# A change to a kernel

A Trainium2 kernel in Tile. Each change is traced through the code before it is run; then its result is given, and at the end why.

## The inputs

From the reference program:

~~~python
D_MODEL = 2048
BATCH = 1
SEQ = 256
DEPTH = 1
HEAD_DIM = 128
ATTN_GROUPS = ((128, 1), (512, 4), (2048, 16))
HEADS_PER_GROUP = 4
N_ATTN_HEADS = HEADS_PER_GROUP * len(ATTN_GROUPS)
ATTN_WIDTH = N_ATTN_HEADS * HEAD_DIM
ATTN_OUT_WIDTH = HEADS_PER_GROUP * HEAD_DIM
ROPE_THETA = 10000.0
POOL_WINDOWS = (2, 4, 8, 16)
POOL_GROUP_DIM = D_MODEL // 8
POOL_WIDTH = len(POOL_WINDOWS) * POOL_GROUP_DIM
N_MEM = 256
MEM_HEADS = 4
MEM_HEAD_DIM = D_MODEL // 8
MEM_WIDTH = MEM_HEADS * MEM_HEAD_DIM
N_BRANCHES = 3
IN_COLS = POOL_WIDTH + 3 * ATTN_WIDTH + MEM_WIDTH + N_BRANCHES * D_MODEL
D_FF = 5632
EPS = 1e-6
NEG = -1e30
kernel_name = "hybrid_gated_pool_dilated_mem_encoder"
_drawn_inputs = setup_inputs
def setup_inputs(seed: int = 0) -> dict:
    key = jax.random.key(seed)
    ks = iter(jax.random.split(key, 32))
    L = DEPTH
    def w(shape, fan_in):
        return jax.random.normal(next(ks), shape, jnp.float32) * fan_in ** -0.5
    def gain(shape):
        return 1.0 + 0.02 * jax.random.normal(next(ks), shape, jnp.float32)
    return {
        "x": jax.random.normal(next(ks), (BATCH, SEQ, D_MODEL), jnp.float32),
        "mem": jax.random.normal(next(ks), (BATCH, N_MEM, D_MODEL), jnp.float32),
        "positions": jnp.broadcast_to(jnp.arange(SEQ, dtype=jnp.int32), (BATCH, SEQ)),
        "ffn1_norm": gain((L, D_MODEL)),
        "ffn1_w_gate": w((L, D_MODEL, D_FF), D_MODEL),
        "ffn1_w_up": w((L, D_MODEL, D_FF), D_MODEL),
        "ffn1_w_down": w((L, D_FF, D_MODEL), D_FF),
        "mix_norm": gain((L, D_MODEL)),
        "w_in": w((L, D_MODEL, IN_COLS), D_MODEL),
        "b_gate": 0.01 * jax.random.normal(next(ks), (L, N_BRANCHES * D_MODEL), jnp.float32),
        "pool_w": w((L, len(POOL_WINDOWS), POOL_GROUP_DIM, POOL_GROUP_DIM), POOL_GROUP_DIM),
        "pool_scale": gain((L, POOL_WIDTH)),
        "mem_norm": gain((L, D_MODEL)),
        "w_mem_kv": w((L, D_MODEL, 2 * MEM_WIDTH), D_MODEL),
        "w_up_pool": w((L, POOL_WIDTH, D_MODEL), POOL_WIDTH),
        "w_up_attn": w((L, ATTN_OUT_WIDTH, D_MODEL), ATTN_OUT_WIDTH),
        "w_up_mem": w((L, MEM_WIDTH, D_MODEL), MEM_WIDTH),
        "w_out": w((L, D_MODEL, D_MODEL), D_MODEL),
        "ffn2_norm": gain((L, D_MODEL)),
        "ffn2_w_gate": w((L, D_MODEL, D_FF), D_MODEL),
        "ffn2_w_up": w((L, D_MODEL, D_FF), D_MODEL),
        "ffn2_w_down": w((L, D_FF, D_MODEL), D_FF),
        "final_norm": gain((D_MODEL,)),
    }
def setup_inputs(seed=0):
    import zlib
    import numpy as np
    out = dict(_drawn_inputs(seed))
    spreads = {}
    factors = {'ffn1_norm': 6.409,
     'mix_norm': 5.801,
     'b_gate': 35.837,
     'pool_scale': 20.088,
     'mem_norm': 35.058,
     'ffn2_norm': 25.261,
     'final_norm': 21.102}
    for name, (base, spread) in spreads.items():
        noise = np.random.default_rng([zlib.crc32(name.encode()), seed]).standard_normal(out[name].shape)
        drawn = base * np.exp(spread * noise) if base else spread * noise
        out[name] = __import__('jax').numpy.asarray(drawn.astype(out[name].dtype))
    for name, factor in factors.items():
        out[name] = (out[name] * factor).astype(out[name].dtype)
    return out
~~~

## The kernel

This version passes the check below. Parts that the changes do not touch are left out, as marked.

~~~python
from contextlib import ExitStack
import numpy as np
import concourse.bass as bass
import concourse.tile as tile
from concourse import mybir
from concourse._compat import with_exitstack
F32 = mybir.dt.float32
F32R = mybir.dt.float32r
BF16 = mybir.dt.bfloat16
I32 = mybir.dt.int32
AF = mybir.ActivationFunctionType
ALU = mybir.AluOpType
AX = mybir.AxisListType
P = 128
S = 256
T = S // P
D = 2048
KB = D // P
DFF = 5632
CW = 512
NCH = D // CW
EPS = 1e-6
NEG = -1e30
HEADS = 4
GROUPS = ((128, 1), (512, 4), (2048, 16))
WINDOWS = (2, 4, 8, 16)
POOLW = 1024
ATTNW = 1536
MEMW = 1024
C_Q = POOLW
C_K = C_Q + ATTNW
C_V = C_K + ATTNW
C_M = C_V + ATTNW
C_G = C_M + MEMW
# ... lines 35 to 42 stand in the diff
        314159265358979323846264338327950288419716939937510582097494459230781640628620899,
        10 ** 80,
    )
    rest = 1 / (2 * pi)
    parts = []
    for bits in (14, 26, 38, 50, 62):
        n = int(rest * 2 ** bits)
        parts.append(float(n) / 2.0 ** bits)
        rest -= Fraction(n, 2 ** bits)
    return parts
@with_exitstack
def tile_encoder_layer(ctx: ExitStack, tc: tile.TileContext, a: dict, out: bass.AP):
    nc = tc.nc
    sb = ctx.enter_context(tc.tile_pool(name="sb", bufs=1))
    ps = ctx.enter_context(tc.tile_pool(name="ps", bufs=1, space=bass.MemoryType.PSUM))
    count = [0]
    def nm(s):
# ... lines 60 to 66 stand in the diff
        return sb.tile(shape, dtype, tag="tmp", bufs=4, name=nm(name))
    def half_tmp(shape, dtype, name):
# ... lines 69 to 78 stand in the diff
            nc.vector.tensor_sub(lo, src, hi.bitcast(F32))
# ... lines 80 to 102 stand in the diff
        later.extend((f, soon) for f in work)
    def pop(ticks):
        due = max([k + 1 for k, (_, soon) in enumerate(later) if soon], default=0)
        n = max(-(-due // ticks), -(-len(later) // SPREAD))
        for _ in range(min(n, len(later))):
            later.pop(0)[0]()
# ... lines 109 to 120 stand in the diff
            order += [[(kb + k, t) for t in range(T)] for k in range(4)]
        if last:
            tail = sum(order[-6:], [])
            order = order[:-6] + [[x for x in tail if x[1] == t] for t in range(T)]
        W = {}
# ... lines 126 to 165 stand in the diff
        def piece(i):
            for j in range(4):
                nc.vector.transpose(to[32 * j : 32 * j + 32, :, :, i], frm[32 * i : 32 * i + 32, :, :, j])
        return [lambda i=i: piece(i) for i in range(4)]
    def transposed(src, gain=None):
        L = lslot()
        pending.add(id(L))
        y = tmp([P, 4, S], "turned")
        def split_piece(half):
            r = slice(2 * half, 2 * half + 2)
            if gain is None:
                split(L[:, 0, r], L[:, 1, r], y[:, r])
            else:
                for j in range(2 * half, 2 * half + 2):
                    split(L[:, 0, j], L[:, 1, j], y[:, j], gain[:, j : j + 1])
            if half:
                pending.discard(id(L))
        queue(*turn_pieces(y, src))
# ... lines 184 to 190 stand in the diff
    def rstd_of(ssq, nt=T, r=None):
        if r is None:
            r = rstd_tile(nt)
        v, q = small([P, nt]), small([P, nt])
        nc.vector.reduce_sum(v, ssq, axis=AX.X)
        nc.vector.tensor_scalar(v, v, 1.0 / D, EPS, op0=ALU.mult, op1=ALU.add)
        nc.scalar.activation(q, v, AF.Sqrt)
        nc.vector.reciprocal(r, q)
        nc.vector.tensor_mul(q, r, r)
        nc.vector.tensor_mul(q, q, v)
        nc.vector.tensor_scalar(q, q, -0.5, 1.5, op0=ALU.mult, op1=ALU.add)
        nc.vector.tensor_mul(r, r, q)
        return r
    def late_rstd(ssq):
        r = rstd_tile()
        queue(lambda: rstd_of(ssq, r=r))
# ... lines 207 to 271 stand in the diff
        freq = tmp([P, H], "freq")
        pos_i = sb.tile([P, T], I32, name="pos_i")
        pos = small([P, T], "pos")
        work = slot([P, 14, T * H], F32, "angle")
        hi_r = slot([P, T * H], F32R, "hi_r")
        whole = slot([P, 10, T * H], F32, "whole")
# ... lines 278 to 284 stand in the diff
            nc.vector.tensor_copy(pos, pos_i)
            for t in range(T):
                nc.vector.tensor_scalar(ang[:, t * H : (t + 1) * H], freq, pos[:, t : t + 1], None, op0=ALU.mult)
            nc.vector.tensor_copy(hi_r, ang)
            nc.vector.tensor_copy(hi, hi_r.bitcast(F32))
            nc.vector.tensor_sub(lo, ang, hi)
            for i, part in enumerate(turn_parts()):
                nc.vector.tensor_scalar(work[:, i], lo, part, None, op0=ALU.mult)
                nc.vector.tensor_scalar(work[:, 5 + i], hi, part, None, op0=ALU.mult)
        def within(m):
            nc.vector.tensor_scalar(whole, prod, m, -m, op0=ALU.add, op1=ALU.add)
            nc.vector.tensor_sub(prod, prod, whole)
        def wrap(x):
            nc.vector.tensor_scalar(whole[:, 0], x, ROUND, -ROUND, op0=ALU.add, op1=ALU.add)
            nc.vector.tensor_sub(x, x, whole[:, 0])
        def total():
            nc.vector.tensor_add(acc, work[:, 4], work[:, 9])
            wrap(acc)
            for i in (3, 8, 2, 7, 1, 6, 0, 5):
                nc.vector.tensor_add(acc, acc, work[:, i])
                wrap(acc)
        def tables():
            quarter = ang
            nc.vector.tensor_scalar_add(quarter, acc, 0.25)
            wrap(quarter)
            scale = float(np.float32(2 * np.pi))
            for t in range(T):
                c, s = quarter[:, t * H : (t + 1) * H], acc[:, t * H : (t + 1) * H]
                nc.scalar.activation(rope[:, t, 0, :H], c, AF.Sin, scale=scale)
                nc.scalar.activation(rope[:, t, 0, H:], c, AF.Sin, scale=scale)
                nc.scalar.activation(rope[:, t, 1, :H], s, AF.Sin, scale=-scale)
                nc.scalar.activation(rope[:, t, 1, H:], s, AF.Sin, scale=scale)
        return [load, angles, lambda: within(ROUND_FAR), lambda: within(ROUND), total, tables]
    mem_lhs_in = []
    mem_rstd = []
    def mem_pieces():
        ssq = ssq_tile()
        def squares(t):
            mt = slot([P, D], F32, "mem")
            nc.sync.dma_start(out=mt, in_=a["mem"][t * P : (t + 1) * P, :])
            for n in range(NCH):
                sumsq(ssq, t, n, mt[:, n * CW : (n + 1) * CW])
            if t == T - 1:
                mem_rstd.append(rstd_of(ssq))
        def operand(n):
            L = lslot()
            for f in chunk_lhs(L, a["memT"], n, g_mem):
# ... lines 332 to 347 stand in the diff
        src = X[:, :, n * CW : (n + 1) * CW]
# ... lines 349 to 355 stand in the diff
    )
    rstd2 = late_rstd(ssq2)
    def scaled_copy(dst, acc, r):
        def copy(t):
            nc.scalar.activation(dst[:, t], acc[t], AF.Copy, scale=r[:, t : t + 1])
        queue(*(lambda t=t: copy(t) for t in range(T)), soon=True)
    def scaled_split(dst, acc, r):
        def part(t):
            split(dst[:, 0, t], dst[:, 1, t], acc[t], r[:, t : t + 1])
        queue(*(lambda t=t: part(t) for t in range(T)), soon=True)
    w_in = a["w_in"]
    mem_lhs = [lslot() for _ in range(2)]
    THREE = ((1, 0), (0, 0), (0, 1))
    def mem_head(qT, kT, v, h):
        state = {}
        def scores():
            b = bank([P, T, S])
# ... lines 373 to 381 left out
            scale = 256 ** -0.5
            nc.vector.reduce_max(mx, b, axis=AX.X)
            nc.vector.tensor_scalar(mx, mx, -scale, None, op0=ALU.mult)
            p = half_tmp([P, T, S], F32, "pm")
            for t in range(T):
                nc.scalar.activation(
                    p[:, t], b[:, t], AF.Exp, bias=mx[:, t : t + 1], scale=scale, accum_out=den[:, t : t + 1]
                )
            nc.vector.reciprocal(den, den)
            for t in range(T):
                nc.vector.tensor_scalar(p[:, t], p[:, t], den[:, t : t + 1], None, op0=ALU.mult)
            state["p"] = p
        def turn(i):
            if i == 0:
                state["y"] = half_tmp([P, 2, S], F32, "pmT")
                state["turn"] = turn_pieces(state["y"], state["p"])
            state["turn"][i]()
        def values(L):
            y = state["y"]
            pT = tmp([P, 2, 2, S], "pTs", F32R)
            split(pT[:, 0], pT[:, 1], y)
            b = bank([P, 2, S])
# ... lines 404 to 412 left out
            split(L[:, 0, j : j + 2], L[:, 1, j : j + 2], b)
        return scores, turn, values
    for n in range(2):
        acc = gemm(mem_lhs_in, a["w_mem_kv"], 0, n * CW)
        s = tmp([P, T, CW], "km")
        scaled_copy(s, acc, mem_rstd[0])
        kT = transposed(s)
        acc = gemm(mem_lhs_in, a["w_mem_kv"], 0, MEMW + n * CW)
        v = slot([P, 2, T, CW], F32R, "vm")
        scaled_split(v, acc, mem_rstd[0])
        acc = gemm(lhs_mix, w_in, 0, C_M + n * CW)
        s = tmp([P, T, CW], "qm")
        scaled_copy(s, acc, rstd2)
        qT = transposed(s)
        pending.add(id(mem_lhs[n]))
        heads = [mem_head(qT, kT, v, h) for h in range(2)]
        turns = [[lambda i=i, turn=turn: turn(i) for i in range(4)] for _, turn, _ in heads]
        values = [lambda values=values, n=n: values(mem_lhs[n]) for _, _, values in heads]
        queue(heads[0][0])
        queue(*turns[0])
        queue(heads[1][0], values[0])
        queue(*turns[1])
        queue(values[1])
        queue(lambda n=n: pending.discard(id(mem_lhs[n])))
    band = slot([P, 4, T, S], F32R, "band")
    band_f = slot([P, 4, T, S], F32, "band_f")
    nc.sync.dma_start(out=band_f, in_=a["band"])
    def convert_band(g):
        nc.scalar.activation(band[:, g : g + 2], band_f[:, g : g + 2], AF.Copy)
    queue(*(lambda g=g: convert_band(g) for g in (0, 2)))
    pool_lhs = [lslot(), lslot()]
    def pooling(n, u):
        inv = tmp([P, 2, S], "inv")
        nc.sync.dma_start(out=inv, in_=a["inv_count"][:, 2 * n : 2 * n + 2, :])
        pw_f = tmp([P, 4, S], "pool_w")
# ... lines 448 to 450 left out
        pw = lslot()
        split(pw[:, 0], pw[:, 1], pw_f)
        pooled = lslot()
        for g in range(2):
            b = bank([P, 2, S])
            for cb in range(2):
                c = (2 * g + cb) * P
                for kb in range(T):
                    for part in (1, 0):
                        nc.tensor.matmul(
                            b[:, cb], u[:, part, kb, c : c + P], band[:, 2 * n + g, kb],
                            start=kb == 0 and part == 1, stop=kb == T - 1 and part == 0,
                        )
            m = tmp([P, 2, S], "mean")
            nc.vector.tensor_mul(m, b, inv[:, g].unsqueeze(1).to_broadcast([P, 2, S]))
            r = slice(2 * g, 2 * g + 2)
            split(pooled[:, 0, r], pooled[:, 1, r], m)
        L = pool_lhs[n]
        for g in range(2):
            b = bank([P, 2, S])
            for db in range(2):
                for cb in range(2):
                    j = 2 * g + cb
                    c = slice(db * P, (db + 1) * P)
# ... lines 475 to 479 left out
            for db in range(2):
                j = 2 * g + db
                s = pool_scale[:, 4 * n + j : 4 * n + j + 1]
                split(L[:, 0, j], L[:, 1, j], b[:, db], s)
    for n in range(2):
        pending.add(id(pool_lhs[n]))
        acc = gemm(lhs_mix, w_in, 0, n * CW)
        u = slot([P, 2, T, CW], F32R, "u")
        scaled_split(u, acc, rstd2)
        queue(lambda n=n, u=u: pooling(n, u))
        queue(lambda n=n: pending.discard(id(pool_lhs[n])))
    merged = [slot([P, T, 2 * CW], F32, "merged") for _ in range(2)]
# ... lines 492 to 498 stand in the diff
        acc = gemm(lhs_mix, w_in, 0, C_G + i * D + n * CW)
        g = tmp([P, T, CW], "gate")
        def gate(t, acc=acc):
            nc.vector.scalar_tensor_tensor(
                g[:, t], acc[t], rstd2[:, t : t + 1], bg, op0=ALU.mult, op1=ALU.add
            )
            nc.scalar.activation(g[:, t], g[:, t], AF.Sigmoid)
        queue(*(lambda t=t: gate(t) for t in range(T)), soon=True)
        if beside is not None:
            queue(beside)
        y = gemm(lhs, w_up, 0, n * CW)
        m = merged_chunk(n)
        def merge(t):
            if first:
                nc.vector.tensor_mul(m[:, t], y[t], g[:, t])
            else:
                nc.vector.tensor_mul(g[:, t], y[t], g[:, t])
                nc.vector.tensor_add(m[:, t], m[:, t], g[:, t])
        queue(*(lambda t=t: merge(t) for t in range(T)), soon=True)
    for n in range(NCH):
        gated(0, n, pool_lhs, a["w_up_pool"], True)
    def scale_rope():
        for t in range(T):
            nc.vector.tensor_scalar(rope[:, t], rope[:, t], rstd2[:, t : t + 1], None, op0=ALU.mult)
    queue(scale_rope)
    qkT = [slot([P, 2, HEADS, S], F32, "qkT") for _ in GROUPS]
    v01 = slot([P, 2, T, CW], F32, "v01")
    values = [v01[:, 0], v01[:, 1], slot([P, T, CW], F32, "v2")]
    for g in range(3):
        for sel, c0 in enumerate((C_Q, C_K)):
            acc = gemm(lhs_mix, w_in, 0, c0 + g * CW)
            r = tmp([P, T, CW], "rot")
            s = tmp([P, T, CW], "swap")
            def rotate(t, acc=acc, r=r, s=s):
                src = acc[t].rearrange("p (h d) -> p h d", h=HEADS)
                rt = r[:, t].rearrange("p (h d) -> p h d", h=HEADS)
                st = s[:, t].rearrange("p (h d) -> p h d", h=HEADS)
                cos, sin = rope[:, t, 0], rope[:, t, 1]
                nc.vector.tensor_mul(rt, src, cos.unsqueeze(1).to_broadcast([P, HEADS, P]))
                nc.vector.tensor_mul(
                    st[:, :, :H], src[:, :, H:], sin[:, :H].unsqueeze(1).to_broadcast([P, HEADS, H])
                )
                nc.vector.tensor_mul(
                    st[:, :, H:], src[:, :, :H], sin[:, H:].unsqueeze(1).to_broadcast([P, HEADS, H])
                )
                nc.vector.tensor_add(r[:, t], r[:, t], s[:, t])
            queue(*(lambda t=t, f=rotate: f(t) for t in range(T)), soon=True)
            queue(*turn_pieces(qkT[g][:, sel], r))
# ... lines 547 to 552 stand in the diff
            b = bank([P, 2 * S])
            blk = slice(t * P, (t + 1) * P)
            nc.tensor.matmul(b[:, :S], qkT[0][:, 0, h, blk], qkT[0][:, 1, h], start=True, stop=True)
            for g in (1, 2):
                c = S + (g - 1) * P
                nc.tensor.matmul(
                    b[:, c : c + P], qkT[g][:, 0, h, blk], qkT[g][:, 1, h, blk], start=True, stop=True
                )
            nc.vector.tensor_add(p[:, t], b, mask[:, t])
        mx, den = small([P, T]), small([P, T])
        scale = 128 ** -0.5
        nc.vector.reduce_max(mx, p, axis=AX.X)
        nc.vector.tensor_scalar(mx, mx, -scale, None, op0=ALU.mult)
        for t in range(T):
            nc.scalar.activation(
                p[:, t], p[:, t], AF.Exp, bias=mx[:, t : t + 1], scale=scale, accum_out=den[:, t : t + 1]
            )
        nc.vector.reciprocal(den, den)
        for t in range(T):
            nc.vector.tensor_scalar(p[:, t], p[:, t], den[:, t : t + 1], None, op0=ALU.mult)
        state["pT"] = tmp([P, 4, S], "pT")
        state["turn"] = turn_pieces(state["pT"], p)
    def mix_values(h, pT):
        b = bank([P, S])
        cols = slice(h * P, (h + 1) * P)
        for mb in range(T):
            nc.tensor.matmul(b, values[0][:, mb, cols], pT[:, mb], start=mb == 0, stop=False)
        for g in (1, 2):
            for t in range(T):
                blk = slice(t * P, (t + 1) * P)
                nc.tensor.matmul(
                    b[:, blk], values[g][:, t, cols], pT[:, 1 + g, blk], start=False, stop=g == 2 and t == T - 1
                )
        split(attn_lhs[0][:, 0, h], attn_lhs[0][:, 1, h], b)
    for n in range(NCH):
        state = {}
        queue(lambda h=n, state=state: scores(h, state))
        queue(*(lambda i=i, state=state: state["turn"][i]() for i in range(4)))
        gated(2, n, mem_lhs, a["w_up_mem"], False, lambda h=n, state=state: mix_values(h, state["pT"]))
    pending.add(id(attn_lhs[0]))
    queue(lambda: pending.discard(id(attn_lhs[0])))
    merged_lhs = []
# ... lines 595 to 601 stand in the diff
        xs = X[:, :, n * CW : (n + 1) * CW]
        def residual(t, n=n, acc=acc, xs=xs):
# ... lines 604 to 618 stand in the diff
            nc.scalar.activation(one, ssq4[:, 0, :1], AF.Sqrt)
        if n == NCH - 1:
            r = rstd_of(ssq4[:, t : t + 1], 1)
            rows = slice(t * P, (t + 1) * P)
            for c0, c1, c2 in ((0, 640, 1024), (1024, 1664, 2048)):
                nc.vector.tensor_scalar(XG[t][:, c0:c1], XG[t][:, c0:c1], r, None, op0=ALU.mult)
                nc.scalar.activation(XG[t][:, c1:c2], XG[t][:, c1:c2], AF.Copy, scale=r)
                (nc.scalar if c0 else nc.sync).dma_start(out=out[rows, c0:c2], in_=XG[t][:, c0:c2])
    ffn(lhs3, [rstd3], a["ffn2_w_gate"], a["ffn2_w_up"], a["ffn2_w_down"], after2)
    flush()
# ... lines 629 to 632 left out
def _token_order():
    r = np.arange(16).reshape(4, 4).T.reshape(-1)
    return (r[:, None] + 16 * np.arange(S // 16)).reshape(-1)
def _constants():
    i = _token_order()
    blocks = i.reshape(T, P)
    near = np.abs(blocks[:, :, None] - i) <= GROUPS[0][0] // 2
    apart = blocks[:, :, None] - blocks[:, None, :]
    keep = np.concatenate([near] + [apart % dil == 0 for _, dil in GROUPS[1:]], axis=2)
    mask = np.where(keep, 0.0, NEG).astype(np.float32).transpose(1, 0, 2)
    bands, counts = [], []
    for w in WINDOWS:
        lo, hi = np.clip(i - w // 2, 0, S), np.clip(i + w // 2 + 1, 0, S)
        inside = (i[:, None] >= lo) & (i[:, None] < hi)
        bands.append(inside - (hi - lo) * np.eye(S))
        counts.append(hi - lo)
    band = np.stack(bands).astype(np.float32).reshape(4, T, P, S).transpose(2, 0, 1, 3)
    inv = np.float32(1) / np.stack(counts).astype(np.float32)
    freq = np.float32(10000.0) ** (-np.arange(64, dtype=np.float32) / np.float32(64))
    return {
        "mask": mask,
        "band": band,
        "inv_count": np.broadcast_to(inv, (P, 4, S)),
        "freq": np.broadcast_to(freq.astype(np.float32), (P, 64)),
    }
def kernel(**inputs):
    import concourse.bacc as _bacc
    from concourse.bass_utils import run_bass_kernel_spmd as _run
    i = {k: np.asarray(v) for k, v in inputs.items()}
    order = _token_order()
    x = i["x"][0][order]
    def columns(v):
        return v.reshape(-1, P).T
    def blocks(v):
        return v.reshape(S, KB, P).transpose(2, 1, 0)
    def tiles(w):
        k, n = w.shape
        w = w.reshape(k // CW, 4, P, n // CW, CW).transpose(3, 0, 2, 1, 4)
        return w.reshape(n // CW, k // CW, P, 4 * CW)
    arrays = {
        "x": x,
        "xT": blocks(x),
        "mem": i["mem"][0],
        "memT": blocks(i["mem"][0]),
        "positions": i["positions"][0][order].reshape(T, P).T,
# ... lines 678 to 680 left out
        "final_norm": i["final_norm"].reshape(1, D),
    }
    for k in _MATRICES:
        arrays[k] = tiles(i[k][0])
# ... lines 685 to 687 left out
    arrays = {f"in_{k}": np.ascontiguousarray(v) for k, v in arrays.items()}
    nc = _bacc.Bacc("TRN2", target_bir_lowering=False, num_devices=1)
    args = {
        k[3:]: nc.dram_tensor(k, v.shape, mybir.dt.from_np(v.dtype), kind="ExternalInput").ap()
# ... lines 692 to 700 left out
~~~

## The check

Each version is built for the chip and then run in the instruction-level simulator with its race detector on. The run must end, and the outputs must be finite and agree with the reference within bounds. A version can fail by a data race, a semaphore race, a deadlock, NaN or inf, wrong values, a read of memory that it has not written, or a refusal by the build. The simulator fills memory that was never written with NaN and refuses most reads of bytes that still belong to an earlier tile. Tile gives a tile its slot at its first write; tiles of one tag take their slots in the order in which the code first writes them, while other ready work may be reordered; a deadlock over slots is found when the kernel is built.

## Change 1, to the kernel above

~~~diff
--- before.py
+++ after.py
@@ -35,8 +35,11 @@
 ROUND = 1.5 * 2.0 ** 23
 ROUND_FAR = 1.5 * 2.0 ** 33
 WARM = 9
-SPREAD = 16
-QUARTERS = {1: (0,), 2: (1,), 3: (2, 3)}
+SPREAD = 32
+SEVEN = (0, 2, 5)
+OPENING = (1, 0, 3, 2, 4, 5, 6, 7)
+QUARTERS = {3: (0,), 2: (1,), 4: (2,), 5: (3,)}
+PARTS = ((0, 2), (2, 5), (5, 8), (8, 11))
 def turn_parts():
     from fractions import Fraction
     pi = Fraction(
@@ -60,7 +63,7 @@
         count[0] += 1
         return f"{s}{count[0]}"
     def slot(shape, dtype=F32, name="slot"):
-        return sb.tile(shape, dtype, tag="slot", bufs=13, name=nm(name))
+        return sb.tile(shape, dtype, tag="slot", bufs=14, name=nm(name))
     def lslot():
         return slot([P, 2, 4, S], F32R, "lhs")
     def tmp(shape, name="tmp", dtype=F32):
@@ -69,10 +72,15 @@
         return sb.tile(shape, dtype, tag="half", bufs=2, name=nm(name))
     def small(shape, name="sm"):
         return sb.tile(shape, F32, tag="small", bufs=10, name=nm(name))
-    def acc_tile():
-        return ps.tile([P, T, CW], F32, tag="acc", bufs=2, name=nm("acc"))
-    def bank(shape):
-        return ps.tile(shape, F32, tag="bank", bufs=4, name=nm("bank"))
+    def psum(i, shape, name="bank"):
+        return ps.tile(shape, F32, tag=f"p{i}", bufs=1, name=nm(name))
+    turn = {"acc": 0, "bank": 0}
+    def acc_banks(sets=((0, 1), (2, 3))):
+        turn["acc"] += 1
+        return [psum(i, [P, CW], "acc") for i in sets[turn["acc"] % len(sets)]]
+    def bank(shape, among=(4, 5, 6, 7)):
+        turn["bank"] += 1
+        return psum(among[turn["bank"] % len(among)], shape)
     def split(hi, lo, src, scale=None):
         if scale is None:
             nc.scalar.activation(hi, src, AF.Copy)
@@ -80,23 +88,44 @@
         else:
             nc.scalar.activation(hi, src, AF.Copy, scale=scale)
             nc.vector.scalar_tensor_tensor(lo, src, scale, hi.bitcast(F32), op0=ALU.mult, op1=ALU.subtract)
-    def weights(w, row, col, piece=4, beside=()):
+    def operands():
+        return [sb.tile([P, 4, CW], F32R, tag=tag, bufs=2, name=nm(tag)) for tag in ("wh", "wl")]
+    def weights(w, row, col):
         wf = sb.tile([P, 4, CW], F32, tag="wf", bufs=3, name=nm("wf"))
-        block = w[col // CW, row // CW].rearrange("p (k c) -> p k c", k=4)
+        nc.sync.dma_start(out=wf, in_=w[col // CW, row // CW].rearrange("p (k c) -> p k c", k=4))
+        wh, wl = operands()
+        for r in (slice(0, 2), slice(2, 4)):
+            split(wh[:, r], wl[:, r], wf[:, r])
+        return wh, wl
+    def pair_weights(w, cols, j, seven, piece=2, beside=()):
+        wf = sb.tile([P, 4, CW], F32, tag="wf", bufs=3, name=nm("wf"))
         beside = list(beside)
-        halves = [
-            [sb.tile([P, 2, CW], F32R, tag=tag, bufs=4, name=nm(tag)) for tag in ("wh", "wl")] for _ in range(2)
-        ]
-        for k in range(0, 4, piece):
-            if beside:
-                beside.pop(0)()
-            nc.sync.dma_start(out=wf[:, k : k + piece], in_=block[:, k : k + piece])
-            step = min(piece, 2)
-            for j in range(k, k + piece, step):
-                wh, wl = halves[j // 2]
-                r = slice(j % 2, j % 2 + step)
-                split(wh[:, r], wl[:, r], wf[:, j : j + step])
-        return halves
+        wh, wl = operands()
+        raw = 3 if seven else 4
+        for n in range(2):
+            block = w[n][cols[n] // CW, j // 2].rearrange("p (k c) -> p k c", k=4)
+            for k in range(0, 2, piece):
+                if beside:
+                    beside.pop(0)()
+                r = slice(2 * n + k, 2 * n + k + piece)
+                nc.sync.dma_start(out=wf[:, r], in_=block[:, 2 * (j % 2) + k : 2 * (j % 2) + k + piece])
+                if piece < 2:
+                    split(wh[:, r], wl[:, r], wf[:, r])
+        if not seven:
+            if piece == 2:
+                for r in (slice(0, 2), slice(2, 4)):
+                    split(wh[:, r], wl[:, r], wf[:, r])
+            return wh, wl
+        sums = slot([P, 4, CW], F32, "sums")
+        nc.vector.tensor_add(sums[:, 0:2], wf[:, 1:3], wf[:, 3:4].to_broadcast([P, 2, CW]))
+        nc.vector.tensor_add(sums[:, 2], sums[:, 0], wf[:, 2])
+        nc.vector.tensor_add(sums[:, 3], sums[:, 2], wf[:, 0])
+        th, tl = slot([P, 4, CW], F32R, "sumsh"), slot([P, 4, CW], F32R, "sumsl")
+        for r in (slice(0, 2), slice(2, 4)):
+            nc.scalar.activation(th[:, r], sums[:, r], AF.Copy)
+        nc.vector.tensor_sub(tl, sums, th.bitcast(F32))
+        split(wh[:, :3], wl[:, :3], wf[:, :3])
+        return wh, wl, th, tl
     later = []
     pending = set()
     def queue(*work, soon=False):
@@ -109,12 +138,8 @@
     def flush():
         while later:
             later.pop(0)[0]()
-    def gemm(lhs, w, row, col, before=None, piece=None, last=False):
-        if last:
-            parts = [bank([P, CW]) for _ in range(T)]
-        else:
-            acc = acc_tile()
-            parts = [acc[:, t] for t in range(T)]
+    def gemm(lhs, w, row, col, last=False, sets=((0, 1), (2, 3))):
+        parts = acc_banks(sets)
         n = 4 * len(lhs)
         order = []
         for kb in range(0, n, 4):
@@ -126,40 +151,176 @@
         for pairs in order:
             for kb, t in pairs:
                 if kb // 4 not in W:
-                    beside = before(kb // 4) if before is not None else ()
-                    W[kb // 4] = weights(w, row + kb * P, col, piece(kb // 4) if piece else 4, beside or ())
+                    W[kb // 4] = weights(w, row + kb * P, col)
                 L = lhs[kb // 4]
                 if t == 0 and kb % 4 == 0 and id(L) in pending:
                     flush()
-                if t == 0 and kb % 2 == 0 and kb:
-                    pop((n - kb) // 2)
-                wh, wl = W[kb // 4][kb // 2 % 2]
-                hi = L[:, 0, kb % 4, t * P : (t + 1) * P]
-                lo = L[:, 1, kb % 4, t * P : (t + 1) * P]
-                nc.tensor.matmul(parts[t], lo, wh[:, kb % 2], start=kb == 0, stop=False)
-                nc.tensor.matmul(parts[t], hi, wh[:, kb % 2], start=False, stop=False)
-                nc.tensor.matmul(parts[t], hi, wl[:, kb % 2], start=False, stop=kb == n - 1)
+                if t == 0 and kb:
+                    pop(n - kb)
+                wh, wl = W[kb // 4]
+                k = kb % 4
+                hi = L[:, 0, k, t * P : (t + 1) * P]
+                lo = L[:, 1, k, t * P : (t + 1) * P]
+                nc.tensor.matmul(parts[t], lo, wh[:, k], start=kb == 0, stop=False)
+                nc.tensor.matmul(parts[t], hi, wh[:, k], start=False, stop=False)
+                nc.tensor.matmul(parts[t], hi, wl[:, k], start=False, stop=kb == n - 1)
         return parts
+    SEVEN_PRODUCTS = {
+        "q1": (2, 0, 1), "q6": (6, 1, 2), "q7": (5, 1, 1), "q5": (4, 1, 0), "q2": (0, 0, 0), "q4": (1, 1, 3), "q3": (7, 0, 2),
+    }
+    EIGHT_PRODUCTS = {"q2": (0, 0), "q4": (1, 0), "q3": (0, 1), "q8": (1, 1)}
+    BANK = {"q1": 0, "q6": 1, "q7": 2, "q5": 3, "q2": 4, "q4": 5, "q3": 6, "q8": 7}
+    def pair_gemm(lhs, w, cols, order, out, after_seven=(), before=None, pieces=None):
+        Q = {}
+        def product(q, lhsh, lhsl, wh, wl, first, final):
+            if q not in Q:
+                Q[q] = psum(BANK[q], [P, CW], q)
+            nc.tensor.matmul(Q[q], lhsl, wh, start=first, stop=False)
+            nc.tensor.matmul(Q[q], lhsh, wh, start=False, stop=False)
+            nc.tensor.matmul(Q[q], lhsh, wl, start=False, stop=final)
+        def steps(j, W, uses, total):
+            kind, L = lhs[j]
+            if kind:
+                for q, (i, sums, b) in SEVEN_PRODUCTS.items():
+                    uses[q] += 1
+                    yield q, (L[:, 0, i], L[:, 1, i], W[2 * sums][:, b], W[2 * sums + 1][:, b]), uses[q] == 1, uses[q] == total[q]
+            else:
+                tile, half = L
+                for q, (t, n) in EIGHT_PRODUCTS.items():
+                    for k in range(2):
+                        uses[q] += 1
+                        tok = slice(t * P, (t + 1) * P)
+                        b = 2 * n + k
+                        yield q, (
+                            tile[:, 0, 2 * half + k, tok], tile[:, 1, 2 * half + k, tok], W[0][:, b], W[1][:, b]
+                        ), uses[q] == 1, uses[q] == total[q]
+        sevens = [j for j in order if lhs[j][0]]
+        total = {q: 0 for q in BANK}
+        for j in order:
+            if lhs[j][0]:
+                for q in SEVEN_PRODUCTS:
+                    total[q] += 1
+            else:
+                for q in EIGHT_PRODUCTS:
+                    total[q] += 2
+        uses = {q: 0 for q in BANK}
+        left = sum(7 if lhs[j][0] else 8 for j in order)
+        for j in order:
+            if id(lhs[j]) in pending:
+                flush()
+            beside = before(j) if before is not None else ()
+            W = pair_weights(w, cols, j, lhs[j][0], pieces(j) if pieces else 2, beside or ())
+            for i, (q, ops, first, final) in enumerate(steps(j, W, uses, total)):
+                product(q, *ops, first, final)
+                left -= 1
+                if final:
+                    finish(q, Q, out)
+                if left:
+                    pop(left)
+            if j == sevens[-1]:
+                queue(*after_seven, soon=True)
+    def finish(q, Q, out):
+        (c11, c21), (c12, c22) = [[out[n][:, t] for t in range(T)] for n in range(2)]
+        if q == "q1":
+            nc.scalar.activation(c11, Q["q1"], AF.Copy)
+        elif q == "q6":
+            Q["v"] = half_tmp([P, CW], F32, "v")
+            nc.vector.tensor_sub(Q["v"], Q["q6"], c11)
+        elif q == "q7":
+            nc.vector.tensor_sub(c21, Q["q7"], Q["v"])
+        elif q == "q5":
+            nc.vector.tensor_add(c12, Q["q5"], Q["v"])
+            nc.vector.tensor_sub(c22, Q["q5"], c21)
+        else:
+            c = {"q2": c11, "q4": c21, "q3": c12, "q8": c22}[q]
+            nc.vector.tensor_add(c, Q[q], c)
     one = sb.tile([P, 1], F32, name="one")
     nc.vector.memset(one, 1.0)
     nc.scalar.activation(one, one, AF.Copy)
     idle_in = slot([P, CW], BF16, "idle")
     nc.vector.memset(idle_in, 0.0)
-    idle_out = bank([P, CW])
+    idle_out = psum(7, [P, CW], "idle")
     for _ in range(WARM):
         nc.tensor.matmul(idle_out, idle_in[:, :P], idle_in, start=True, stop=True)
     gains = sb.tile([P, 4 * KB + 8], F32, name="gains")
     nc.sync.dma_start(out=gains, in_=a["gains"])
     g_ffn1, g_mix, g_mem, g_ffn2 = (gains[:, i * KB : (i + 1) * KB] for i in range(4))
     pool_scale = gains[:, 4 * KB :]
+    ident = sb.tile([P, P], F32, name="ident")
+    nc.gpsimd.memset(ident, 1.0)
+    nc.gpsimd.affine_select(
+        out=ident, in_=ident, pattern=[[-1, P]], base=0, channel_multiplier=1, compare_op=ALU.is_equal, fill=0.0
+    )
     X = sb.tile([P, T, D], F32, name="X")
-    def chunk_lhs(L, src, n, gain, piece=4):
+    def chunk_lhs(L, src, n, gain):
         xt = tmp([P, 4, S], "xt")
-        def part(j):
-            nc.sync.dma_start(out=xt[:, j : j + piece], in_=src[:, 4 * n + j : 4 * n + j + piece, :])
-            for k in range(j, j + piece):
+        def part():
+            nc.sync.dma_start(out=xt, in_=src[:, 4 * n : 4 * n + 4, :])
+            for k in range(4):
                 split(L[:, 0, k], L[:, 1, k], xt[:, k], gain[:, 4 * n + k : 4 * n + k + 1])
-        return [lambda j=j: part(j) for j in range(0, 4, piece)]
+        return [part]
+    def pair_tiles():
+        kept, tiles = [], []
+        for j in range(KB // 2):
+            if j in SEVEN:
+                tiles.append((True, slot([P, 2, 8, P], F32R, "seven")))
+            else:
+                if len(kept) % 2 == 0:
+                    shared = lslot()
+                kept.append(j)
+                tiles.append((False, (shared, (len(kept) - 1) % 2)))
+        return tiles
+    def fill_pair(place, src, gain):
+        seven, L = place
+        if not seven:
+            tile, half = L
+            def part(k):
+                j = 2 * half + k
+                split(tile[:, 0, j], tile[:, 1, j], src()[:, k], gain[:, k : k + 1])
+            return [lambda k=k: part(k) for k in range(2)]
+        F = tmp([P, 8, P], "blocks")
+        def own(k):
+            nc.scalar.activation(
+                F[:, 2 * k : 2 * k + 2], src()[:, k].rearrange("p (t c) -> p t c", t=T), AF.Copy, scale=gain[:, k : k + 1]
+            )
+        def sums():
+            nc.vector.tensor_sub(F[:, 4], F[:, 3], F[:, 1])
+            nc.vector.tensor_sub(F[:, 5], F[:, 2], F[:, 3])
+            nc.vector.tensor_sub(F[:, 6], F[:, 2], F[:, 4])
+            nc.vector.tensor_sub(F[:, 7], F[:, 0], F[:, 6])
+        def parts():
+            split(L[:, 0], L[:, 1], F)
+        return [lambda: own(0), lambda: own(1), sums, parts]
+    def turn_steps(src, half, among, then):
+        state = {}
+        def one(k, t):
+            if not state:
+                state["b"] = bank([P, 2, S], among)
+            c = (2 * half + k) * P
+            nc.tensor.transpose(state["b"][:, k, t * P : (t + 1) * P], src[:, t, c : c + P], ident)
+        return [lambda k=k, t=t: one(k, t) for k in range(2) for t in range(T)] + then(lambda: state["b"])
+    def turned_lhs(src, among, gain=None):
+        L = lslot()
+        pending.add(id(L))
+        def then(half):
+            def part(b, k=slice(0, 2)):
+                r = slice(2 * half + k.start, 2 * half + k.stop)
+                split(L[:, 0, r], L[:, 1, r], b()[:, k], None if gain is None else gain[:, r])
+                if half and k.stop == 2:
+                    pending.discard(id(L))
+            if gain is None:
+                return lambda b: [lambda: part(b)]
+            return lambda b: [lambda k=k: part(b, slice(k, k + 1)) for k in range(2)]
+        return L, [f for half in range(2) for f in turn_steps(src, half, among, then(half))]
+    def turned_pairs(places, n, src, among, gain):
+        pieces = []
+        for half in range(2):
+            place = places[2 * n + half]
+            pending.add(id(place))
+            g = gain[:, 2 * half : 2 * half + 2]
+            pieces += turn_steps(src, half, among, lambda b, place=place, g=g: fill_pair(place, b, g))
+            pieces.append(lambda place=place: pending.discard(id(place)))
+        return pieces
     def turn_pieces(dst, src):
         to = dst.rearrange("p k (t i c) -> p t k i c", t=T, c=32)
         frm = src.rearrange("p t (k j c) -> p t k j c", j=4, c=32)
@@ -184,7 +345,7 @@
         queue(*(lambda half=half: split_piece(half) for half in range(2)))
         return L
     def sumsq(ssq, t, n, src):
-        junk = sb.tile([P, CW], BF16, tag="junk", bufs=1, name=nm("junk"))
+        junk = half_tmp([P, CW], BF16, "junk")
         nc.scalar.activation(junk, src, AF.Square, accum_out=ssq[:, t, n : n + 1])
     def rstd_tile(nt=T):
         return sb.tile([P, nt], F32, tag="rstd", bufs=4, name=nm("rstd"))
@@ -207,65 +368,64 @@
         return r
     def ssq_tile():
         return sb.tile([P, T, NCH], F32, tag="ssq", bufs=2, name=nm("ssq"))
-    lhs1 = [lslot() for _ in range(NCH)]
+    lhs1 = pair_tiles()
     ssq1 = ssq_tile()
     rstd1 = []
-    def load_x(n):
-        return chunk_lhs(lhs1[n], a["xT"], n, g_ffn1, 1 if n == 0 else 2)
-    def load_rows(k, then):
-        quarters = QUARTERS.get(k, ())
-        for q in quarters:
+    def load_x(j):
+        xt = tmp([P, 2, S], "xt")
+        step = 1 if j == OPENING[0] else 2
+        fill = fill_pair(lhs1[j], lambda: xt, g_ffn1[:, 2 * j : 2 * j + 2])
+        def part(k):
+            nc.sync.dma_start(out=xt[:, k : k + step], in_=a["xT"][:, 2 * j + k : 2 * j + k + step, :])
+            for f in fill[k : k + step] if step == 1 else fill:
+                f()
+        def rows(q):
             t, half = q // 2, slice((q % 2) * D // 2, (q % 2 + 1) * D // 2)
             nc.sync.dma_start(out=X[:, t, half], in_=a["x"][t * P : (t + 1) * P, half])
-            def squares(q=q, t=t):
+            def squares():
                 for n in (2 * (q % 2), 2 * (q % 2) + 1):
                     sumsq(ssq1, t, n, X[:, t, n * CW : (n + 1) * CW])
             queue(squares)
-        if QUARTERS[3][-1] in quarters:
-            queue(lambda: rstd1.append(rstd_of(ssq1)))
-            queue(*then, soon=True)
+        pieces = [lambda k=k: part(k) for k in range(0, 2, step)]
+        return pieces + [lambda q=q: rows(q) for q in QUARTERS.get(j, ())]
     def ffn(lhs, rstd, w_gate, w_up, w_down, after_chunk, operand=None, first=None, side=()):
-        side = list(side)
-        done = 0
-        for part, chunks in enumerate(((0, 6), (6, 11))):
+        for part, chunks in enumerate(PARTS):
             hT = []
+            turns = []
             for c in range(*chunks):
                 opening = c == 0 and first is not None
-                kw = dict(before=first, piece=lambda k: 1 if k == 0 else 2) if opening else {}
-                gate = gemm(lhs, w_gate, 0, c * CW, **kw)
-                s = tmp([P, T, CW], "silu")
-                def silu(t, s=s, gate=gate):
-                    nc.scalar.activation(s[:, t], gate[t], AF.Silu, scale=rstd[0][:, t : t + 1])
-                after = [lambda t=t, f=silu: f(t) for t in range(T)]
-                if not opening:
-                    queue(*after, soon=True)
-                if side:
-                    queue(side.pop(0))
-                up = gemm(lhs, w_up, 0, c * CW, before=(lambda k: load_rows(k, after)) if opening else None)
-                def product(t, s=s, up=up):
+                kw = dict(before=first, pieces=lambda j: 1 if j == OPENING[0] else 2) if opening else {}
+                g, u = tmp([P, T, CW], "gate"), tmp([P, T, CW], "up")
+                order = OPENING if opening else range(KB // 2)
+                pair_gemm(lhs, (w_gate, w_up), (c * CW, c * CW), order, (g, u), turns, **kw)
+                if opening:
+                    queue(lambda: rstd.append(rstd_of(ssq1)), soon=True)
+                def silu(t, g=g):
+                    nc.scalar.activation(g[:, t], g[:, t], AF.Silu, scale=rstd[0][:, t : t + 1])
+                def product(t, g=g, u=u):
                     nc.vector.scalar_tensor_tensor(
-                        s[:, t], up[t], rstd[0][:, t : t + 1], s[:, t], op0=ALU.mult, op1=ALU.mult
+                        u[:, t], u[:, t], rstd[0][:, t : t + 1], g[:, t], op0=ALU.mult, op1=ALU.mult
                     )
-                queue(*(lambda t=t, f=product: f(t) for t in range(T)), soon=True)
-                hT.append(transposed(s))
-                if side:
-                    queue(side.pop(0))
+                queue(*(lambda t=t, f=f: f(t) for t in range(T) for f in (silu, product)), soon=True)
+                L, turns = turned_lhs(u, (0, 1) if c + 1 < chunks[1] else (4, 5))
+                hT.append(L)
+            queue(*turns)
+            pieces = list(side[part]) if side else []
             for n in range(NCH):
-                last = part == 1 and n == NCH - 1 and first is None
-                acc = gemm(hT, w_down, done * CW, n * CW, last=last)
-                def residual(t, n=n, acc=acc, part=part):
+                final = part == len(PARTS) - 1
+                acc = gemm(
+                    hT, w_down, chunks[0] * CW, n * CW, last=final and n == NCH - 1 and first is None, sets=((0, 1), (2, 3))
+                )
+                def residual(t, n=n, acc=acc, final=final):
                     xs = X[:, t, n * CW : (n + 1) * CW]
                     nc.vector.scalar_tensor_tensor(xs, acc[t], 0.5, xs, op0=ALU.mult, op1=ALU.add)
-                    if part == 1:
+                    if final:
                         after_chunk(n, t)
                 queue(*(lambda t=t, f=residual: f(t) for t in range(T)), soon=True)
-                if part == 1 and operand is not None:
+                if final and operand is not None:
                     operand(n)
-                if side:
-                    queue(side.pop(0))
-            done = chunks[1]
-        assert not side
-    mask = sb.tile([P, T, 2 * S], F32, name="mask")
+                for _ in range(-(-len(pieces) // (NCH - n))):
+                    queue(pieces.pop(0))
     rope = sb.tile([P, T, 2, P], F32, name="rope")
     H = 64
     def rope_pieces():
@@ -278,7 +438,6 @@
         ang, hi, lo, acc = work[:, 10], work[:, 11], work[:, 12], work[:, 13]
         prod = work[:, :10]
         def load():
-            nc.sync.dma_start(out=mask, in_=a["mask"])
             nc.sync.dma_start(out=freq, in_=a["freq"])
             nc.sync.dma_start(out=pos_i, in_=a["positions"])
         def angles():
@@ -332,16 +491,9 @@
                 f()
             mem_lhs_in.append(L)
         return [lambda t=t: squares(t) for t in range(T)], [lambda n=n: operand(n) for n in range(NCH)]
-    def idle():
-        pass
     def side_work():
         mem_ssq, mem_ops = mem_pieces()
-        pieces = rope_pieces()
-        pieces = [idle] + pieces + [idle] + mem_ssq
-        pieces += [idle] * (12 + NCH - len(pieces)) + [idle, idle]
-        for f in mem_ops:
-            pieces += [f, idle]
-        return pieces
+        return [rope_pieces(), mem_ssq, [], mem_ops]
     lhs_mix = []
     ssq2 = ssq_tile()
     def after1(n, t):
@@ -349,7 +501,9 @@
         sumsq(ssq2, t, n, src[:, t])
     def operand1(n):
         src = X[:, :, n * CW : (n + 1) * CW]
-        lhs_mix.append(transposed(src, g_mix[:, 4 * n : 4 * n + 4]))
+        L, pieces = turned_lhs(src, (4, 5, 6, 7), g_mix[:, 4 * n : 4 * n + 4])
+        lhs_mix.append(L)
+        queue(*pieces)
     ffn(
         lhs1, rstd1, a["ffn1_w_gate"], a["ffn1_w_up"], a["ffn1_w_down"], after1,
         operand1, first=load_x, side=side_work(),
@@ -492,7 +646,7 @@
     def merged_chunk(n):
         return merged[n // 2][:, :, (n % 2) * CW : (n % 2 + 1) * CW]
     def gated(i, n, lhs, w_up, first, beside=None):
-        bg = sb.tile([P, CW], F32, tag="bg", bufs=2, name=nm("bg"))
+        bg = half_tmp([P, CW], F32, "bg")
         nc.sync.dma_start(
             out=bg, in_=a["b_gate"][:, i * D + n * CW : i * D + (n + 1) * CW].partition_broadcast(P)
         )
@@ -547,6 +701,8 @@
         acc = gemm(lhs_mix, w_in, 0, C_V + g * CW)
         scaled_copy(values[g], acc, rstd2)
     attn_lhs = [lslot()]
+    mask = slot([P, T, 2 * S], F32, "mask")
+    nc.sync.dma_start(out=mask, in_=a["mask"])
     def scores(h, state):
         p = tmp([P, T, 2 * S], "p")
         for t in range(T):
@@ -595,7 +751,7 @@
     for n in range(NCH):
         gated(1, n, attn_lhs, a["w_up_attn"], False)
         merged_lhs.append(transposed(merged_chunk(n)))
-    lhs3 = []
+    lhs3 = pair_tiles()
     ssq3 = ssq_tile()
     for n in range(NCH):
         acc = gemm(merged_lhs, a["w_out"], 0, n * CW)
@@ -604,15 +760,18 @@
             nc.vector.tensor_add(xs[:, t], acc[t], xs[:, t])
             sumsq(ssq3, t, n, xs[:, t])
         queue(*(lambda t=t, f=residual: f(t) for t in range(T)), soon=True)
-        lhs3.append(transposed(xs, g_ffn2[:, 4 * n : 4 * n + 4]))
+        queue(*turned_pairs(lhs3, n, xs, (4, 5, 6, 7), g_ffn2[:, 4 * n : 4 * n + 4]))
     rstd3 = late_rstd(ssq3)
     ssq4 = ssq_tile()
-    gf = slot([P, D], F32, "gf")
-    XG = [slot([P, D], F32, "xg") for _ in range(T)]
+    gains4 = []
+    XG = []
     def after2(n, t):
         c = slice(n * CW, (n + 1) * CW)
         if n == 0 and t == 0:
-            nc.sync.dma_start(out=gf, in_=a["final_norm"].partition_broadcast(P))
+            gains4.append(slot([P, D], F32, "gf"))
+            XG.extend(slot([P, D], F32, "xg") for _ in range(T))
+            nc.sync.dma_start(out=gains4[0], in_=a["final_norm"].partition_broadcast(P))
+        gf = gains4[0]
         sumsq(ssq4, t, n, X[:, t, c])
         nc.vector.tensor_mul(XG[t][:, c], X[:, t, c], gf[:, c])
         if n == 2 and t == T - 1:
~~~

### Trace

**1. The hunks, in order.**
- Constants: SPREAD becomes 32; SEVEN, OPENING, QUARTERS and PARTS set the new order.
- `slot`: bufs go from 13 to 14.
- PSUM: `acc` (2 x 2 banks, bufs=2) and `bank` (bufs=4) become eight tags p0..p7 with bufs=1. Accumulators take p0..p3, and `bank` by default walks a fixed rotation over p4..p7.
- Weights: `wh`/`wl` are [P,4,CW], bufs=2. `pair_weights` adds three slots: sums, th, tl.
- `gemm` loses before/piece. `pair_gemm` and `finish` are new, using all eight banks.
- `ident` and the TensorE turns (`turn_steps`, `turned_lhs`, `turned_pairs`) are new, as is `fill_pair`.
- `junk` and `bg` move to tag half (bufs=2).
- `ffn` is rewritten in four parts; the side work is regrouped.
- `mask` becomes a slot, loaded just before attention.
- `lhs3` uses `pair_tiles`; `gf` and XG are made late.

**2. Is the seven-product algebra right?** `own` gives F0=A11, F1=A21, F2=A12, F3=A22. So F4=A22-A21, F5=A12-A22, F6=A12-A22+A21, F7=A11-F6. The weight blocks are wf0=B11, wf1=B21, wf2=B12, wf3=B22, and the sums are B21+B22, B12+B22, B21+B22+B12, and all four. With v=q6-q1: q7-v+q4 gives A21B11+A22B21; q5+v+q3 gives A11B12+A12B22; q5-(q7-v) gives A21B12+A22B22. `c22` reads `c21` in the q5 branch. The last seven is j=5, while q4 becomes final only at j=7, so the order holds. The eight-product q8 joins c22. The algebra is correct.

**3. Operands.** `nc.vector.tensor_sub(Q["v"], Q["q6"], c11)` and its companions have one PSUM input each, as the Trainium skill's PSUM page demands. Every bank tile is [P,512] or [P,2,256] fp32, exactly 2 KiB. The fp32 transposes write disjoint columns of one bank and nothing accumulates there. `ident` is written by gpsimd into SBUF before any use. No refusal is seen.

**4. Space.** Growth: one slot, 8192 bytes, plus `ident`, 512. Removed: `mask` 4096, `bg` 2 x 2048, `junk` 1024. The net is -512 bytes. wh/wl stay at 32 KiB. PSUM stays at eight banks. Space closes.

**5. Slots in the first FFN.** lhs1 is three seven-slots plus three shared ones, 6. A seven chunk adds 3, rope up to 3, hT up to 3. Rope is queued during part 0's down gemms and its remainder pops early in part 1: 6+3+3=12. In part 3, 6+3 and at most 3 hT make 12. After the last pair_gemm: mem operands 4, lhs_mix 4, hT 3, which is 11. All are below 14.

**6. Tag half.** Could `bg` meet live `pm`/`pmT`? The `u` split is queued `soon=True` behind the mem heads, so `due` forces all of them out during the second pooling gemm, before the first `gated`. In `finish`, v is the only long holder and junk is released after its own write. This closes.

**7. Slots during attention.** Tiles live at the first `mix_values`:
- lhs_mix: 4, still needed by every gate gemm through `gated(1, ...)`.
- mem_lhs: 2, needed until the y gemm of `gated(2, 3)`.
- merged: 2.
- qkT: 3, until `scores(3)`.
- v01 and v2: 2, until `mix_values(3)`.
- `mask = slot(...)`: 1, until `scores(3)`.

That is 14, all of the pool. `split(attn_lhs[0][:, 0, h], ...)` then makes the first write of a fifteenth.

The same count before the change was 13 + 1 = 14 against 13 slots, and that version passes. So a one-slot deficit has to be survivable there. The blocked split of head 0 merely waits until `scores(3)` retires and qkT is freed. The old `bank` tag had four interchangeable buffers: mix 0, 1 and 2 pin three, and `scores(3)` runs through the fourth one token block at a time. The question is whether the new banks still allow that.

**8. The rotation by hand.** Only `scores` (two) and `mix_values` (one) call `bank` here. `later` is FIFO, so the code order is scores0, mix0, scores1, mix1, scores2. Call the rotation's tags a, b, c, d:
- scores0: a, b, released by `tensor_add(p[:, t], b, mask[:, t])`.
- mix0: c. Its only readers are the ACT copy and the DVE subtraction in `split`. The copy writes attn_lhs, which has no slot, so c stays held.
- scores1: d, a, released.
- mix1: b, held for the same reason.
- scores2, t=0: c. Its tag has `bufs=1`, and c is pinned by mix0.

So scores2 cannot start its first matmul, and scores3 is behind it. qkT and mask are never released, and v01 and v2 need mix3, which is later still.

**9. Can another slot come free?** mem_lhs does not depend on attention data, and its y gemms use p0..p3. However, `gated(2,2)` takes `g = tmp(...)`, tag tmp. scores2's `p` is of the same tag and its first write comes earlier in code: `scores(2)` and its turns are queued ahead of gate 2, so `p` is written first. `p` is first written by `tensor_add` from the blocked bank, hence g2 cannot be first written. Gate 2's accumulators are not drained, so the gate gemm of `gated(2,3)`, which returns to the same two-bank set, waits. Its y gemm, the last reader of mem_lhs, comes after and needs the set held by y2, whose merge reads g2. mem_lhs is therefore never freed. lhs_mix and merged serve still later gates.

The cycle is complete: attn_lhs slot -> scores3 or y gemm 3 -> scores2 -> bank c -> mix0's split -> attn_lhs slot. Reordering ready work does not open it, because every edge is a slot or a fixed bank.

**10. The remaining places.** lhs3 takes 6 slots while merged_lhs holds 4, with X as source: 10. `gf` and XG start after the last pair_gemm: 3 + hT 3. Neither is tight. A smaller point: `turned_lhs(..., (0, 1))` uses p0 and p1 only after q1 and q6 are finished at j=5, and `pop(1)` empties the soon items before the next product. It closes.

**11. Weighing.** The arithmetic, space and operands hold. The one finding is the slot cycle at head 0's mix: `mask` in a slot uses up the added buffer, and the one-buffer bank tags remove the slack that let the old deficit resolve. It depends on no timing, and the build's scheduler should meet it before anything runs. The forecast is a deadlock found when the kernel is built. The doubt left is the tiles' exact release points in the scheduler.

Verdict before the run: it deadlocks (chance of passing: 14 in 100).

### Result

The version deadlocked.

~~~text
DeadlockException: Deadlock detected!
Tile lhs1178_8974 (needed by I-9188, InstActivation from kernel.py::86) is waiting for a slot of tag 'slot' of pool 'sb' (bufs=14); all of that tag's slots are held by lhs700_4925, lhs716_5043, lhs733_5171, lhs751_5300, lhs753_5302, lhs754_5303, mask1179_8975, merged927_6743, merged928_6744, qkT1035_7635, qkT1036_7636, qkT1037_7637, v011038_7638, v21039_7639.
Tile bg1304_9987 (needed by I-9988, InstDMACopy from kernel.py::650) is waiting for a slot of tag 'half' of pool 'sb' (bufs=2); all of that tag's slots are held by bg1242_9481, bg1273_9734.
Tile bank1249_9516 (needed by I-9517, InstMatmult from kernel.py::711) is waiting for a slot of tag 'p5' of pool 'ps' (bufs=1); all of that tag's slots are held by bank1207_9181.
Tile acc1274_9736 (needed by I-9746, InstMatmult from kernel.py::164) is waiting for a slot of tag 'p0' of pool 'ps' (bufs=1); all of that tag's slots are held by acc1243_9483.
Tile acc1275_9737 (needed by I-9749, InstMatmult from kernel.py::164) is waiting for a slot of tag 'p1' of pool 'ps' (bufs=1); all of that tag's slots are held by acc1244_9484.
Tile bank1280_9769 (needed by I-9770, InstMatmult from kernel.py::711) is waiting for a slot of tag 'p4' of pool 'ps' (bufs=1); all of that tag's slots are held by bank1238_9434.
Tile wh1289_9845 (needed by I-9847, InstActivation from kernel.py::86) is waiting for a slot of tag 'wh' of pool 'sb' (bufs=2); all of that tag's slots are held by wh1277_9740, wh1286_9797.
Tile wf1301_9955 (needed by I-9956, InstDMACopy from kernel.py::95) is waiting for a slot of tag 'wf' of pool 'sb' (bufs=3); all of that tag's slots are held by wf1288_9843, wf1291_9875, wf1297_9910.
If the tiles on a line above must be live at the same time, raise bufs= for their tag or give some of them another tag.
  line 854, in kernel: with tile.TileContext(nc) as tc:
~~~

## Trying a fix

Steps 7 to 9: lhs1178 is the fifteenth slot, mask1179 among fourteen holders; bank1249 waits on p5, held by bank1207. Mask and v2 each fill half a slot, so they can share one. Contradicting step 10, lhs3's place-7 turn meets q2, q4, q3 and q8 holding p4 to p7.

~~~diff
--- before.py
+++ after.py
@@ -678,5 +678,6 @@
     qkT = [slot([P, 2, HEADS, S], F32, "qkT") for _ in GROUPS]
     v01 = slot([P, 2, T, CW], F32, "v01")
-    values = [v01[:, 0], v01[:, 1], slot([P, T, CW], F32, "v2")]
+    v2mask = slot([P, 2, T, CW], F32, "v2mask")
+    values = [v01[:, 0], v01[:, 1], v2mask[:, 0]]
     for g in range(3):
         for sel, c0 in enumerate((C_Q, C_K)):
@@ -702,5 +703,5 @@
         scaled_copy(values[g], acc, rstd2)
     attn_lhs = [lslot()]
-    mask = slot([P, T, 2 * S], F32, "mask")
+    mask = v2mask[:, 1]
     nc.sync.dma_start(out=mask, in_=a["mask"])
     def scores(h, state):
@@ -763,4 +764,5 @@
         queue(*turned_pairs(lhs3, n, xs, (4, 5, 6, 7), g_ffn2[:, 4 * n : 4 * n + 4]))
     rstd3 = late_rstd(ssq3)
+    flush()
     ssq4 = ssq_tile()
     gains4 = []
~~~

Attention now holds thirteen slots, and attn_lhs takes the fourteenth, so each split frees its bank; no byte of SBUF is added. About 26 pieces remain before the second FFN; place 7's bank would come after nineteen products, while its holders need place 7. The added flush() traces all turns before q1. The doubt left is the unrun second FFN: its late slots, release order and numerical result. Chance of passing: 77 in 100.

The patched version gave wrong values.

~~~text
output 0 (1, 256, 2048): relative error 3.550e-01 (under 2e-2 is asked for); farthest at (0, 38, 360): -25.3912296295166 for 12.411481857299805
~~~

### A second try, on top of the first

The first fault is gone: the version builds and runs to its end, and wrong values that it hid now show. operand(n) puts L in mem_lhs_in only when its queued piece runs, while gemm fixes n = 4 * len(lhs) at the call. The change dropped the idle pieces and queues one mem piece behind each operand1. After the flush at kb 8 of part 3's first down gemm, each n queues 2 residuals, 12 turn pieces and 1 mem piece; each later gemm pops 11. After 33 pops mem_lhs_in holds 2 chunks, so the first key gemm and the first value gemm sum over half of D. All four chunks must exist before those calls; flush() behind rstd2 supplies that. merged_lhs, lhs_mix and hT grow at once and need nothing.

~~~diff
--- before.py
+++ after.py
@@ -510,4 +510,5 @@
     )
     rstd2 = late_rstd(ssq2)
+    flush()
     def scaled_copy(dst, acc, r):
         def copy(t):
~~~

After the flush mem_lhs_in holds four chunks, so every memory gemm sums over all sixteen blocks. The slots stand at 4 for mem, 4 for lhs_mix and at most 3 for hT, which is 11 of 14, and no tile is added. The seven-product algebra and its finishing order, recounted, agree with the plain product. What remains is a slot wait in the memory heads, now that all four chunks live through the second value gemm. Chance of passing: 88 in 100.

The patched version passed the check.

The run confirms the patched version end to end in the simulator (not run on a chip). It cures both shown faults. Each `flush()` gives up interleaving, in the order of the code, the queued pieces with the next gemm. For the memory operands, appending `L` when its piece is queued and marking it pending until it is filled would order less (not run). The `flush()` behind `rstd3` was not tested alone. "the first value gemm sum over half of D" is false: the key gemm pops 14 pieces, so three chunks exist and the first value gemm sums over three quarters of D.

## Why change 1 failed

Work that waits for a slot must not hold a tile, here a bank, that all of the slot's holders need before they can be released; the check's rule on first writes and the message decide this. Before the change `mask` had a tile of its own, and four interchangeable `bank` buffers likely let the scores through (no run isolates this). Sharing one slot between v2 and the mask removes the fifteenth slot.

The second fault has its own rule: `gemm` reads the length of its operand list at the call, so each chunk has to be appended by then. Before the change the `idle` pieces set the memory operands beside the second part's chunks, ahead of its down gemms. The change queued them beside the down gemms of the fourth part, behind the turn pieces, and no pending mark covered an operand that was not yet in the list.

On a chip. The build stops while the instructions are being ordered, so no program exists and nothing reaches a chip.

The trace in hindsight. Steps 7 to 9 decided the deadlock, step 7 by its count of 14 holders; the message lists exactly those. Step 8's bank walk is confirmed at p5. The message adds that scores3 is also stopped on a bank of its own, p4, which by the same walk mix1 holds. The result settles step 11's doubt about release points, but no line of the message names the tmp tag, so step 9's order of `p` before `g` remains reasoned.

Step 11 is false where it calls the slot cycle the one finding: the first patched run gave wrong values. Step 5 counted four memory operands for their slots without asking whether they were in `mem_lhs_in` when `gemm` was called. Step 10 counted slots for lhs3 but not its banks against q2, q4, q3 and q8; that hazard is reasoned and no run showed it. Step 3 says that every bank tile is exactly 2 KiB, but `bank([P, S])` in `mix_values` is 1 KiB per partition; nothing rested on that.

To carry over. When a change moves a tile into a shared tag, or splits an interchangeable PSUM tag into fixed one-buffer tags, count the slots live at each first write, and ask whether the work that frees one needs a bank or another tile held by the blocked reader. When a change regroups queued work, check that each list a queued piece fills is complete when its length is read.
